# A change to a kernel

A Trainium2 kernel in Tile. Each change is traced through the code before it is run; then its result is given, and at the end why.

## The inputs

From the reference program:

~~~python
D_MODEL = 1024
BATCH = 1
SEQ = 4096
DEPTH = 1
N_MIXERS = 4
EPS = 1e-6
NEG = -1e30
BIG = 1e30
T5_BUCKETS = 32
T5_MAX_DIST = 128
ATTN_HEADS = 16
HEAD_DIM = D_MODEL // ATTN_HEADS
KV_HEADS = 4
GQA = ATTN_HEADS // KV_HEADS
Q_BLOCK = 128
SWA_WINDOW = 128
RWKV_HEAD = 64
RWKV_HEADS = D_MODEL // RWKV_HEAD
RWKV_LORA_W = 64
RWKV_LORA_A = 64
RWKV_GN_EPS = 64e-5
NSA_CMP_LEN = 32
NSA_CMP_STRIDE = 16
NSA_CMP_HIDDEN = 128
NSA_SEL_LEN = 64
NSA_TOPK = 16
NSA_WINDOW = 512
NSA_SEL_QCHUNK = 64
LRU_WIDTH = 1280
LRU_BLOCKS = 16
LRU_BLOCK = LRU_WIDTH // LRU_BLOCKS
LRU_C = 8.0
CONV_WIDTH = 4
kernel_name = "hybrid_swa_rwkv7_nsa_rglru_trunk"
~~~

The reference program's inputs, by name, type and shape:

~~~text
x: float32 [1, 4096, 1024]
t5_table: float32 [32, 16]
norm_g: float32 [1, 1024]
final_g: float32 [1024]
a_w_in: float32 [1, 1024, 2560]
a_sinks: float32 [1, 16]
a_w_out: float32 [1, 1024, 1024]
b_mu: float32 [0, 6, 1024]
b_w_in: float32 [0, 1024, 4096]
b_w0: float32 [0, 1024]
b_w1: float32 [0, 1024, 64]
b_w2: float32 [0, 64, 1024]
b_a0: float32 [0, 1024]
b_a1: float32 [0, 1024, 64]
b_a2: float32 [0, 64, 1024]
b_k_k: float32 [0, 1024]
b_k_a: float32 [0, 1024]
b_r_k: float32 [0, 16, 64]
b_lnx_w: float32 [0, 1024]
b_lnx_b: float32 [0, 1024]
b_w_out: float32 [0, 1024, 1024]
c_w_in: float32 [0, 1024, 3632]
c_cmp_pos_k: float32 [0, 32, 64]
c_cmp_k_w1: float32 [0, 2048, 128]
c_cmp_k_w2: float32 [0, 128, 64]
c_cmp_pos_v: float32 [0, 32, 64]
c_cmp_v_w1: float32 [0, 2048, 128]
c_cmp_v_w2: float32 [0, 128, 64]
c_w_out: float32 [0, 1024, 1024]
d_w_in: float32 [0, 1024, 2560]
d_conv_w: float32 [0, 4, 1280]
d_conv_b: float32 [0, 1280]
d_gate_a_w: float32 [0, 16, 80, 80]
d_gate_a_b: float32 [0, 1280]
d_gate_x_w: float32 [0, 16, 80, 80]
d_gate_x_b: float32 [0, 1280]
d_lambda: float32 [0, 1280]
d_w_out: float32 [0, 1280, 1024]
~~~

## The kernel

This version passes the check below.

~~~python
import math
from contextlib import ExitStack
import numpy as np
import concourse.bass as bass
import concourse.tile as tile
from concourse import mybir
from concourse._compat import with_exitstack
F32 = mybir.dt.float32
F16 = mybir.dt.float16
I32 = mybir.dt.int32
AF = mybir.ActivationFunctionType
OP = mybir.AluOpType
AX = mybir.AxisListType
T = 4096
D = 1024
H = 16
G = 4
HD = 64
P = 128
KC = D // P
TB = 256
NTB = T // TB
WIN = 128
BUCKETS = 32
MAX_DIST = 128
EPS = 1e-6
BIG = 1e34
SX = 2.0 ** 6
SW = 2.0 ** 6
SQ = 2.0 ** 4
SP = 2.0 ** 10
SY = 2.0 ** 2
SO = 2.0 ** 8
PROJ = SX * SW
SCORE = SQ * SQ * math.sqrt(HD)
YS = SY / (SQ * SP * 2.0 * PROJ)
def one_hot_buckets():
    exact = BUCKETS // 2
    hot = np.zeros((BUCKETS, 2 * WIN), np.float32)
    for y in range(2 * WIN):
        d = (WIN - 1 - y) % WIN
        b = d
        if d >= exact:
            b = exact + int(math.log(d / exact) / math.log(MAX_DIST / exact) * (BUCKETS - exact))
            b = min(b, BUCKETS - 1)
        hot[b, y] = 1.0
    return hot
@with_exitstack
def tile_swa_block(ctx, tc, x, t5, norm_g, final_g, w_in, sinks, w_out, hot, out):
    nc = tc.nc
    NQ, NKV = H * HD, G * HD
    const = ctx.enter_context(tc.tile_pool(name="const", bufs=1))
    work = ctx.enter_context(tc.tile_pool(name="work", bufs=1))
    psum = ctx.enter_context(tc.tile_pool(name="psum", bufs=1, space=bass.MemoryType.PSUM))
    dram = ctx.enter_context(tc.tile_pool(name="dram", bufs=1, space=bass.MemoryType.DRAM))
    def ps(tag, bufs, shape=(P, 512), dt=F32):
        return psum.tile(list(shape), dt, tag=tag, name=tag, bufs=bufs)
    gs = const.tile([P, KC], F32, name="gs")
    junk = const.tile([P, D], F16, name="junk")
    mhalf = const.tile([P, 1], F32, name="mhalf")
    nc.vector.memset(mhalf, -0.5)
    nc.scalar.activation(junk[:, 0:1], mhalf, AF.Square)
    xin = {}
    def load_x(tb, t):
        xin[tb, t] = work.tile([P, D], F32, tag="ld", name="xin", bufs=5)
        r0 = tb * TB + t * P
        nc.sync.dma_start(xin[tb, t], x[r0:r0 + P, :])
    load_x(0, 0)
    load_x(0, 1)
    nc.scalar.dma_start(gs, norm_g.rearrange("(c p) -> p c", p=P))
    GROUPS = {"q0": 0, "kv": NQ, "z0": NQ + 2 * NKV, "q1": 512, "z1": NQ + 2 * NKV + 512}
    wh = {n: const.tile([P, KC, 512], F16, name=f"wh_{n}") for n in GROUPS}
    wl = {n: const.tile([P, KC, 512], F16, name=f"wl_{n}") for n in GROUPS}
    def load_w(n, j):
        tag, bufs = (("ld", 5), ("ws", 4))[j % 2]
        st = work.tile([P, 2, 512], F32, tag=tag, name="wst", bufs=bufs)
        src = w_in[2 * j * P:(2 * j + 2) * P, GROUPS[n]:GROUPS[n] + 512]
        nc.sync.dma_start(st, src.rearrange("(c p) f -> p c f", p=P))
        return st
    def split_w(n, j, st):
        for a in range(2):
            kc = 2 * j + a
            g1 = gs[:, kc:kc + 1]
            if n[0] == "z":
                hv = wh[n][:, kc, :].rearrange("p (r g d) -> p g r d", g=2, d=HD)
                lv = wl[n][:, kc, :].rearrange("p (r g d) -> p g r d", g=2, d=HD)
                sv = st[:, a, :].rearrange("p (g r d) -> p g r d", g=2, d=HD)
                nc.scalar.activation(hv, sv, AF.Copy, scale=g1)
                for g in range(2):
                    nc.vector.scalar_tensor_tensor(lv[:, g], sv[:, g], g1, hv[:, g], op0=OP.mult, op1=OP.subtract)
            else:
                nc.scalar.activation(wh[n][:, kc, :], st[:, a, :], AF.Copy, scale=g1)
                nc.vector.scalar_tensor_tensor(wl[n][:, kc, :], st[:, a, :], g1, wh[n][:, kc, :],
                                               op0=OP.mult, op1=OP.subtract)
    STRASSEN = {
        1: (((0, 0, 1), (1, 1, 1)), ((0, 0, 1), (1, 1, 1)), ((0, 0, 1), (1, 1, 1))),
        2: (((1, 0, 1), (1, 1, 1)), ((0, 0, 1),), ((1, 0, 1), (1, 1, -1))),
        3: (((0, 0, 1),), ((0, 1, 1), (1, 1, -1)), ((0, 1, 1), (1, 1, 1))),
        4: (((1, 1, 1),), ((1, 0, 1), (0, 0, -1)), ((0, 0, 1), (1, 0, 1))),
        5: (((0, 0, 1), (0, 1, 1)), ((1, 1, 1),), ((0, 1, 1), (0, 0, -1))),
        6: (((1, 0, 1), (0, 0, -1)), ((0, 0, 1), (0, 1, 1)), ((1, 1, 1),)),
        7: (((0, 1, 1), (1, 1, -1)), ((1, 0, 1), (1, 1, 1)), ((0, 0, 1),)),
    }
    wos = {i: dram.tile([P, 4, 2, 512], F16, name=f"wos{i}") for i in STRASSEN}
    def combine(blocks, of):
        (a, b, _), *more = blocks
        if not more:
            return of(a, b)
        c, d, sign = more[0]
        s = work.tile([P, 512], F32, tag="sum", name="sum", bufs=2)
        nc.gpsimd.tensor_tensor(s, of(a, b), of(c, d), op=OP.add if sign > 0 else OP.subtract)
        return s
    def load_wo(c):
        st = []
        for gp in range(2):
            w = work.tile([P, D], F32, tag="ld", name="wst", bufs=5)
            for g in range(2):
                h = (2 * gp + g) * 4 + c
                nc.sync.dma_start(w[g * HD:(g + 1) * HD, :], w_out[h * HD:(h + 1) * HD, :])
            st.append(w)
        return st
    def split_wo(c, i, st):
        s = combine(STRASSEN[i][1], lambda gp, eh: st[gp][:, eh * 512:(eh + 1) * 512])
        w = work.tile([P, 2, 512], F16, tag="op", name="wo", bufs=4)
        nc.scalar.activation(w[:, 0], s, AF.Copy, scale=SO)
        nc.vector.scalar_tensor_tensor(w[:, 1], s, SO, w[:, 0], op0=OP.mult, op1=OP.subtract)
        nc.sync.dma_start(wos[i][:, c], w)
    ji = const.tile([P, P], I32, name="ji")
    nc.gpsimd.iota(ji, pattern=[[1, P]], base=0, channel_multiplier=-1)
    ident = const.tile([P, P], F32, name="ident")
    nc.vector.tensor_scalar(ident, ji, 0.0, None, op0=OP.is_equal)
    ident16 = const.tile([P, P], F16, name="ident16")
    nc.vector.tensor_copy(ident16, ident)
    own_m = const.tile([P, P], F16, name="own_m")
    nc.vector.tensor_scalar(own_m, ji, 0.0, None, op0=OP.is_ge)
    prev_m = const.tile([P, P], F16, name="prev_m")
    nc.vector.tensor_scalar(prev_m, ji, 0.0, None, op0=OP.is_lt)
    ij = const.tile([P, HD], I32, name="ij")
    for a in range(2):
        nc.gpsimd.iota(ij[a * HD:(a + 1) * HD], pattern=[[-1, HD]], base=0, channel_multiplier=1)
    sel = const.tile([P, HD], I32, name="sel")
    nc.vector.tensor_scalar(sel, ij, 0.0, None, op0=OP.is_ge)
    pre = const.tile([P, 2, P], F32, name="pre")
    nc.vector.memset(pre[:, 0, HD:], -BIG)
    nc.vector.memset(pre[:, 1, :HD], 0.0)
    for r in range(2):
        nc.vector.tensor_scalar(pre[:, r, r * HD:(r + 1) * HD], ij, 0.0, -BIG, op0=OP.is_lt, op1=OP.mult)
    nc.vector.tensor_scalar(gs, gs, SW, None, op0=OP.mult)
    xs = {}
    def x_norm(tb, t):
        rs = work.tile([P, 1], F32, tag="rs", name="rs", bufs=2)
        nc.scalar.activation(junk, xin[tb, t], AF.Square, accum_out=rs)
        ms = work.tile([P, 1], F32, tag="ms", name="ms", bufs=2)
        nc.vector.tensor_scalar(ms, rs, 1.0 / (D * SX * SX), EPS / (SX * SX), op0=OP.mult, op1=OP.add)
        rr = work.tile([P, 1], F32, tag="rr", name="rr", bufs=2)
        nc.gpsimd.tensor_tensor(rr, ms, mhalf, op=OP.pow)
        xs[tb, t] = rr
    def x_scale(tb, t):
        if tb:
            nc.scalar.activation(xin[tb, t], xin[tb, t], AF.Copy, scale=xs[tb, t])
        else:
            nc.vector.tensor_scalar(xin[tb, t], xin[tb, t], xs[tb, t], None, op0=OP.mult)
    xT = {}
    def x_turn(tb, j):
        p = ps("tp", 2)
        pv = p.rearrange("p (c t) -> p c t", c=2)
        for a in range(2):
            for t in range(2):
                kc = 2 * j + a
                nc.tensor.transpose(pv[:, a, t * P:(t + 1) * P], xin[tb, t][:, kc * P:(kc + 1) * P], ident)
        d = work.tile([P, 2, 2, TB], F16, tag="xT", name="xT", bufs=6)
        nc.scalar.activation(d[:, :, 0, :], pv, AF.Copy)
        nc.vector.tensor_tensor(d[:, :, 1, :], pv, d[:, :, 0, :], op=OP.subtract)
        xT[tb, j] = d
    PASSES = ((0, 0), (0, 1), (1, 0))
    def wx(n, wi, kc, c):
        return (wh, wl)[wi][n][:, kc, c * P:(c + 1) * P]
    def xx(tb, xi, kc):
        return xT[tb, kc // 2][:, kc % 2, xi, :]
    def proj_t(tb, n, c, p, a):
        k = 0
        for kc in range(KC):
            for wi, xi in PASSES:
                nc.tensor.matmul(p[:, a * TB:(a + 1) * TB], wx(n, wi, kc, c), xx(tb, xi, kc),
                                 start=k == 0, stop=k == 23)
                k += 1
    Q, K, V, Z = {}, {}, {}, {}
    def evac_q(tb, gp, b, p):
        if b == 0:
            Q[tb, gp] = work.tile([P, 4, 8, HD], F16, tag=f"q{gp}", name="q", bufs=1)
        q = Q[tb, gp]
        pv = p.rearrange("p (c s i) -> p c s i", c=2, i=HD)
        for e in range(2):
            dst = q[0:HD, :, 4 * b + e:4 * b + e + 3:2, :].rearrange("p s c i -> p c s i")
            nc.scalar.activation(dst, pv[e * HD:(e + 1) * HD], AF.Copy, scale=SQ / PROJ)
        for e in range(2):
            for c in range(2):
                h = 4 * b + 2 * c + e
                nc.vector.scalar_tensor_tensor(q[HD:, :, h, :], pv[e * HD:(e + 1) * HD, c], SQ / PROJ,
                                               q[0:HD, :, h, :], op0=OP.mult, op1=OP.subtract)
    def evac_k(tb, p):
        k = work.tile([P, 2, G, P + TB], F16, tag="k", name="k", bufs=2)
        K[tb] = k
        if tb == 0:
            nc.vector.memset(k[:, :, :, 0:P], 0.0)
        else:
            nc.vector.tensor_copy(k[:, :, :, 0:P], K[tb - 1][:, :, :, TB:])
        pv = p.rearrange("p (c t) -> p c t", c=2)
        for e in range(2):
            src = pv[e * HD:(e + 1) * HD]
            hi, lo = k[0:HD, 0, e::2, P:], k[0:HD, 1, e::2, P:]
            nc.scalar.activation(hi, src, AF.Copy, scale=SQ / PROJ)
            nc.vector.scalar_tensor_tensor(lo, src, SQ / PROJ, hi, op0=OP.mult, op1=OP.subtract)
            nc.scalar.activation(k[HD:, 0, e::2, P:], src, AF.Copy, scale=SQ / PROJ)
            nc.vector.tensor_copy(k[HD:, 1, e::2, P:], lo)
    def proj_v(tb, t, p):
        k = 0
        for kc in range(KC):
            for wi, xi in PASSES:
                nc.tensor.matmul(p[:, t * TB:(t + 1) * TB], xx(tb, xi, kc)[:, t * P:(t + 1) * P],
                                 (wh, wl)[wi]["kv"][:, kc, NKV:], start=k == 0, stop=k == 23)
                k += 1
    def evac_v(tb, p):
        v = work.tile([P, 2, 2, NKV], F16, tag="v", name="v", bufs=3)
        V[tb] = v
        pv = p.rearrange("p (t f) -> p t f", t=2)
        nc.scalar.activation(v[:, :, 0, :], pv, AF.Copy, scale=SQ / PROJ)
        nc.vector.scalar_tensor_tensor(v[:, :, 1, :], pv, SQ / PROJ, v[:, :, 0, :], op0=OP.mult, op1=OP.subtract)
    def evac_z(tb, gp, b, p):
        if b == 0:
            Z[tb, gp] = work.tile([P, 4, TB], F32, tag=f"z{gp}", name="z", bufs=1)
        z = Z[tb, gp][:, 2 * b:2 * b + 2, :].rearrange("p c t -> p (c t)")
        nc.scalar.activation(z, p, AF.Tanh, scale=0.5 / PROJ)
        nc.vector.scalar_tensor_tensor(z, z, 1.0, p, op0=OP.add, op1=OP.mult)
    bias = const.tile([P, H // 2, HD + P], F32, name="bias")
    sink = const.tile([P, G, 2, 2], F32, name="sink")
    gf = const.tile([P, D], F32, name="gf")
    def make_bias():
        th = const.tile([BUCKETS, H], F32, name="th")
        nc.sync.dma_start(th, t5)
        hb = const.tile([BUCKETS, 2 * WIN], F32, name="hb")
        nc.sync.dma_start(hb, hot)
        s1 = const.tile([P, H], F32, name="s1")
        nc.sync.dma_start(s1, bass.AP(tensor=sinks.tensor, offset=sinks.offset, ap=[[0, P], [1, H]]))
        pe = ps("tp", 2)
        nc.tensor.matmul(pe[:H, :2 * WIN], th, hb, start=True, stop=True)
        row = const.tile([H, 2 * WIN], F32, name="row")
        nc.vector.tensor_scalar(row, pe[:H, :2 * WIN], SCORE, None, op0=OP.mult)
        scr = dram.tile([H, HD, 2 * WIN], F32, name="scr")
        nc.sync.dma_start(scr, row[:, None, :].to_broadcast([H, HD, 2 * WIN]))
        for e in range(2):
            src = bass.AP(tensor=scr.tensor, offset=scr.offset + e * HD * 2 * WIN + HD - 1,
                          ap=[[2 * WIN - 1, HD], [2 * HD * 2 * WIN, H // 2], [1, HD + P]])
            nc.sync.dma_start(bias[e * HD:(e + 1) * HD], src)
        nc.sync.dma_start(gf, bass.AP(tensor=final_g.tensor, offset=final_g.offset, ap=[[0, P], [1, D]]))
        s4 = s1.rearrange("p (g c e) -> p g c e", g=G, c=2)
        for e in range(2):
            for r in range(2):
                nc.vector.tensor_scalar(sink[e * HD:(e + 1) * HD, :, r, :], s4[e * HD:(e + 1) * HD, :, :, e], SCORE,
                                        None, op0=OP.mult)
    class Pair:
        def __init__(self, tb, gp, t):
            self.tb, self.gp, self.t = tb, gp, t
            self.first = tb == 0 and t == 0
            self.s, self.c, self.m, self.l, self.es, self.ph, self.po, self.pp = ({} for _ in range(8))
        def scores(self, e, r):
            g = 2 * self.gp + e
            q, k = Q[self.tb, self.gp], K[self.tb]
            s = ps("s", 2, (P, 2, 256))
            for hp in range(2):
                lhs = q[:, 2 * self.t + r, 4 * e + 2 * hp:4 * e + 2 * hp + 2, :].rearrange("p h i -> p (h i)")
                for hl in range(2):
                    if r == 0:
                        rhs = k[:, hl, g, self.t * P:self.t * P + 3 * HD]
                    else:
                        a = k[:, hl, g, self.t * P + 3 * HD:self.t * P + 4 * HD]
                        rhs = bass.AP(tensor=a.tensor, offset=a.offset, ap=[a.ap[0], [-HD, 3], [1, HD]])
                    nc.tensor.matmul(s[:, hp, 0:3 * HD], lhs, rhs, start=hl == 0, stop=hl == 1)
            self.s[e, r] = s
        def post(self, e, r):
            g, s = 2 * self.gp + e, self.s.pop((e, r))
            if r == 0:
                self.c[e] = work.tile([P, 4, P], F32, tag="c", name="c", bufs=2)
                self.m[e] = work.tile([P, 4], F32, tag="m", name="m", bufs=3)
            dst, src = (s[:, :, 0:HD], s[:, :, 2 * HD:3 * HD]) if r == 0 else (s[:, :, 2 * HD:3 * HD], s[:, :, 0:HD])
            nc.vector.copy_predicated(dst, sel[:, None, :].to_broadcast([P, 2, HD]), src)
            for hp in range(2):
                u = 2 * r + hp
                b = bias[:, 2 * g + hp, (1 - r) * HD:(1 - r) * HD + P]
                sv = s[:, hp, r * HD:r * HD + P]
                cu = self.c[e][:, u, :]
                if self.first:
                    nc.vector.tensor_tensor(cu, sv, b, op=OP.add)
                    sv, b = cu, pre[:, r, :]
                nc.vector.tensor_tensor_reduce(out=cu, in0=sv, in1=b, scale=1.0, scalar=-3e38, op0=OP.add,
                                               op1=OP.max, accum_out=self.m[e][:, u:u + 1])
        def exps(self, e):
            g = 2 * self.gp + e
            sk = sink[:, g].rearrange("p r c -> p (r c)")
            mx = work.tile([P, 4], F32, tag="mx", name="mx", bufs=3)
            nc.vector.tensor_tensor(mx, self.m[e], sk, op=OP.max)
            nm = work.tile([P, 4], F32, tag="nm", name="nm", bufs=3)
            nc.vector.tensor_scalar(nm, mx, -1.0 / SCORE, None, op0=OP.mult)
            dd = work.tile([P, 4], F32, tag="dd", name="dd", bufs=3)
            nc.vector.tensor_tensor(dd, sk, mx, op=OP.subtract)
            self.l[e] = work.tile([P, 4], F32, tag="l", name="l", bufs=3)
            for u in range(4):
                cu = self.c[e][:, u, :]
                nc.scalar.activation(cu, cu, AF.Exp, bias=nm[:, u:u + 1], scale=1.0 / SCORE,
                                     accum_out=self.l[e][:, u:u + 1])
            es = work.tile([P, 4], F32, tag="es", name="es", bufs=3)
            nc.scalar.activation(es, dd, AF.Exp, scale=1.0 / SCORE)
            self.es[e] = es
        def halves(self, e):
            ls = work.tile([P, 4], F32, tag="ls", name="ls", bufs=3)
            nc.vector.tensor_tensor(ls, self.l[e], self.es[e], op=OP.add)
            rl = work.tile([P, 4], F32, tag="rl", name="rl", bufs=3)
            nc.vector.reciprocal(rl, ls)
            c = self.c[e]
            nc.vector.tensor_tensor(c, c, rl[:, :, None].to_broadcast([P, 4, P]), op=OP.mult)
            ph = work.tile([P, 2, 4, P], F16, tag="ph", name="ph", bufs=2)
            nc.scalar.activation(ph[:, 0], c, AF.Copy, scale=SP)
            nc.vector.scalar_tensor_tensor(ph[:, 1].rearrange("p u j -> p (u j)"), c.rearrange("p u j -> p (u j)"), SP,
                                           ph[:, 0].rearrange("p u j -> p (u j)"), op0=OP.mult, op1=OP.subtract)
            self.ph[e] = ph
        def turn(self, e):
            p = ps("tp", 2).bitcast(F16).rearrange("p (l h q) -> p l h q", l=2, h=4)
            for l in range(2):
                for u in range(4):
                    r, hp = divmod(u, 2)
                    nc.tensor.transpose(p[:, l, 2 * hp:2 * hp + 2, r * HD:(r + 1) * HD], self.ph[e][:, l, u, :], ident16)
            self.po[e] = work.tile([P, 8, P], F16, tag=f"po{e}", name="po", bufs=1)
            p8 = p.rearrange("p l h q -> p (l h) q")
            nc.vector.tensor_tensor(self.po[e], p8, own_m[:, None, :].to_broadcast([P, 8, P]), op=OP.mult)
            if not self.first:
                self.pp[e] = work.tile([P, 8, P], F16, tag=f"pp{e}", name="pp", bufs=1)
                nc.vector.tensor_tensor(self.pp[e], p8, prev_m[:, None, :].to_broadcast([P, 8, P]), op=OP.mult)
        def values(self):
            o = ps("o", 1)
            tb, t = self.tb, self.t
            todo = [(self.po, V[tb], t)]
            if not self.first:
                todo.append((self.pp, V[tb] if t else V[tb - 1], 1 - t))
            n = 3 * len(todo)
            k = 0
            for w, v, vt in todo:
                for vi, pi in PASSES:
                    for e in range(2):
                        g = 2 * self.gp + e
                        nc.tensor.matmul(o[e * HD:(e + 1) * HD, :], v[:, vt, vi, g * HD:(g + 1) * HD],
                                         w[e][:, 4 * pi:4 * pi + 4, :].rearrange("p h q -> p (h q)"),
                                         start=k == 0, stop=k == n - 1)
                    k += 1
            self.o = o
        def gate(self):
            y = work.tile([P, 512], F32, tag=f"y{self.gp}{self.t}", name="y", bufs=1)
            z = Z[self.tb, self.gp][:, :, self.t * P:(self.t + 1) * P]
            nc.vector.scalar_tensor_tensor(y.rearrange("p (h q) -> p h q", h=4),
                                           self.o.rearrange("p (h q) -> p h q", h=4), YS, z, op0=OP.mult, op1=OP.mult)
            Y[self.tb, self.t, self.gp] = y
    Y = {}
    R = {}
    def load_r(tb, t):
        R[tb, t] = work.tile([P, D], F32, tag="ld", name="res", bufs=5)
        r0 = tb * TB + t * P
        nc.sync.dma_start(R[tb, t], x[r0:r0 + P, :])
    YO, WO = {}, {}
    def load_s(i):
        for j in range(2):
            WO[i, j] = work.tile([P, 2, 2, 512], F16, tag="ws", name="ws", bufs=4)
            nc.sync.dma_start(WO[i, j], wos[i][:, 2 * j:2 * j + 2])
    def split_y(tb, i):
        s = combine(STRASSEN[i][0], lambda t, gp: Y[tb, t, gp])
        YO[i] = work.tile([P, 2, 512], F16, tag="op", name="yo", bufs=4)
        nc.scalar.activation(YO[i][:, 0], s, AF.Copy)
        nc.vector.tensor_tensor(YO[i][:, 1], s, YO[i][:, 0], op=OP.subtract)
    def product(i, p):
        k = 0
        for c in range(4):
            for wi, yi in PASSES:
                nc.tensor.matmul(p, YO[i][:, yi, c * P:(c + 1) * P], WO[i, c // 2][:, c % 2, wi, :],
                                 start=k == 0, stop=k == 11)
                k += 1
    def add_product(tb, i, p):
        (t, eh, _), *more = STRASSEN[i][2]
        r = R[tb, t][:, eh * 512:(eh + 1) * 512]
        if more:
            m = work.tile([P, 512], F32, tag="mc", name="mc", bufs=2)
            nc.scalar.activation(m, p, AF.Copy, scale=1.0 / (SY * SO))
        nc.vector.scalar_tensor_tensor(r, p, 1.0 / (SY * SO), r, op0=OP.mult, op1=OP.add)
        if more:
            t, eh, sign = more[0]
            r = R[tb, t][:, eh * 512:(eh + 1) * 512]
            nc.gpsimd.tensor_tensor(r, r, m, op=OP.add if sign > 0 else OP.subtract)
    def out_norm(tb, t):
        r = R[tb, t]
        ss = work.tile([P, 1], F32, tag="ss", name="ss", bufs=2)
        nc.scalar.activation(junk, r, AF.Square, accum_out=ss)
        ms = work.tile([P, 1], F32, tag="oms", name="oms", bufs=2)
        nc.vector.tensor_scalar(ms, ss, 1.0 / D, EPS, op0=OP.mult, op1=OP.add)
        rr = work.tile([P, 1], F32, tag="orr", name="orr", bufs=2)
        nc.gpsimd.tensor_tensor(rr, ms, mhalf, op=OP.pow)
        R[tb, t, "rr"] = rr
    def out_store(tb, t):
        r = R[tb, t]
        nc.vector.scalar_tensor_tensor(r, r, R[tb, t, "rr"], gf, op0=OP.mult, op1=OP.mult)
        r0 = tb * TB + t * P
        nc.sync.dma_start(out[r0:r0 + P, :], r)
    SLOTS = 28
    total = SLOTS * (NTB + 1) + 24
    first = [[] for _ in range(total)]
    before = [[] for _ in range(total)]
    main = [[] for _ in range(total)]
    after = [[] for _ in range(total)]
    def at(where, s, f, *a):
        where[s].append(lambda: f(*a))
    banks = {}
    def filler(s, key, f, evac):
        def go(a):
            if a == 0:
                banks[key] = ps("pj", 3)
            f(banks[key], a)
        at(main, s[0], go, 0)
        at(main, s[1], go, 1)
        at(before, s[1] + 1, lambda: evac(banks.pop(key)))
    def whole(s, f, evac):
        def go():
            banks[s] = ps("pj", 3)
            f(banks[s])
        at(main, s, go)
        at(before, s + 1, lambda: evac(banks.pop(s)))
    PLAN = {"q0": (0, 2), "k": (4,), "v": (6,), "z0": (8, 10), "q1": (14, 17), "z1": (20, 23),
            "pairs": (14, 21, 28, 35), "out": {6: 40, 3: 41, 2: 44, 5: 47, 1: 50, 4: 53, 7: 54}, "res": 36}
    LAST = {"q0": (0, 2), "k": (4,), "v": (6,), "q1": (8, 10), "z0": (12, 14), "z1": (23, 25),
            "pairs": (11, 15, 19, 23), "out": {3: 27, 6: 28, 2: 30, 4: 31, 1: 32, 5: 34, 7: 35}, "res": 27}
    FIRST = dict(PLAN, out={6:45,3:46,2:47,5:49,1:50,4:53,7:54})
    NEXT_TO_LAST = dict(PLAN, out={6: 44, 3: 45, 2: 46, 4: 47, 1: 48, 5: 49, 7: 50})
    for tb in range(NTB):
        s0 = SLOTS * tb
        plan = {0: FIRST, NTB - 1: LAST, NTB - 2: NEXT_TO_LAST}.get(tb, PLAN)
        def two(n, f, evac):
            for b, s in enumerate(plan[n]):
                filler((s0 + s, s0 + s + 1), (n, tb, b), lambda p, a, b=b: f(b, p, a), lambda p, b=b: evac(b, p))
        for gp in range(2):
            q, z = f"q{gp}", f"z{gp}"
            two(q, lambda b, p, a, tb=tb, q=q: proj_t(tb, q, 2 * b + a, p, a),
                lambda b, p, tb=tb, gp=gp: evac_q(tb, gp, b, p))
            two(z, lambda b, p, a, tb=tb, z=z: proj_t(tb, z, 2 * b + a, p, a),
                lambda b, p, tb=tb, gp=gp: evac_z(tb, gp, b, p))
        two("k", lambda b, p, a, tb=tb: proj_t(tb, "kv", a, p, a), lambda b, p, tb=tb: evac_k(tb, p))
        two("v", lambda b, p, a, tb=tb: proj_v(tb, a, p), lambda b, p, tb=tb: evac_v(tb, p))
        for (gp, t), s in zip(((0, 0), (0, 1), (1, 1), (1, 0)), plan["pairs"]):
            pr = Pair(tb, gp, t)
            s += s0
            for i in range(4):
                at(after, s + i, pr.scores, *divmod(i, 2))
                at(first, s + i + 1, pr.post, *divmod(i, 2))
            at(first, s + 2, pr.exps, 0)
            at(first, s + 3, pr.halves, 0)
            at(first, s + 4, pr.exps, 1)
            at(first, s + 5, pr.halves, 1)
            at(first, s + 5, pr.turn, 0)
            at(first, s + 7, pr.turn, 1)
            at(first, s + 9, pr.values)
            at(first, s + 9, pr.gate)
        for i, s in plan["out"].items():
            s += s0
            at(before, s - 5, load_s, i)
            at(before, s - 2, split_y, tb, i)
            whole(s, lambda p, i=i: product(i, p), lambda p, i=i, tb=tb: add_product(tb, i, p))
        s = s0 + max(plan["out"].values()) + 1
        for t in range(2):
            at(before, s0 + plan["res"], load_r, tb, t)
            at(before, s, out_norm, tb, 1 - t)
            at(before, s + 1, out_store, tb, 1 - t)
        if tb + 1 < NTB:
            for t in range(2):
                at(before, s0 + (10 if tb else 4), load_x, tb + 1, t)
                at(before, s0 + (12 if tb else 9), x_norm, tb + 1, t)
                at(before, s0 + (14 if tb else 10), x_scale, tb + 1, t)
            for j in range(4):
                at(before, s0 + (18, 19, 25, 27)[j], x_turn, tb + 1, j)
    order = [(n, j) for n in ("q0", "kv", "z0", "q1", "z1") for j in range(4)]
    for t in range(2):
        x_norm(0, t)
        x_scale(0, t)
    staged = [(n, j, load_w(n, j)) for n, j in order[:3]]
    for j in range(4):
        x_turn(0, j)
    for n, j, w in staged:
        split_w(n, j, w)
    for n, j in order[3:8]:
        split_w(n, j, load_w(n, j))
    for i, (n, j) in enumerate(order[8:]):
        at(before, 1 + i, lambda n=n, j=j: split_w(n, j, load_w(n, j)))
    at(before, 4, make_bias)
    wo = {}
    for c in range(4):
        at(before, 20 + 5 * c, lambda c=c: wo.update({c: load_wo(c)}))
        for i in STRASSEN:
            at(before, 20 + 1 + 5 * c + i // 2, lambda c=c, i=i: split_wo(c, i, wo[c]))
    for s in range(total):
        for fs in (first[s], before[s], main[s], after[s]):
            for f in fs:
                f()
_INS = ["x", "t5_table", "norm_g", "final_g", "a_w_in", "a_sinks", "a_w_out"]
def kernel(**inputs):
    import concourse.bacc as bacc
    from concourse.bass_utils import run_bass_kernel_spmd
    nc = bacc.Bacc("TRN2", target_bir_lowering=False, num_devices=1, dynamic_dma_scratch_size=1024)
    arrays, args = {}, []
    def give(name, a):
        a = np.ascontiguousarray(a)
        arrays[name] = a
        args.append(nc.dram_tensor(name, a.shape, mybir.dt.from_np(a.dtype), kind="ExternalInput").ap())
    shapes = {"x": (T, D), "norm_g": (D,), "a_w_in": (D, -1), "a_sinks": (H,), "a_w_out": (D, D)}
    for n in _INS:
        a = np.asarray(inputs[n])
        give(f"in_{n}", a.reshape(shapes[n]) if n in shapes else a)
    give("in_hot", one_hot_buckets())
    args.append(nc.dram_tensor("out_0", (T, D), F32, kind="ExternalOutput").ap())
    with tile.TileContext(nc, schedule_with_timeline_sim=True) as tc:
        tile_swa_block(tc, *args)
    r = run_bass_kernel_spmd(nc, [arrays], core_ids=[0])
    return np.asarray(r.results[0]["out_0"]).reshape(1, T, D)
~~~

## The check

Each version is built for the chip and then run in the instruction-level simulator with its race detector on. The run must end, and the outputs must be finite and agree with the reference within bounds. A version can fail by a data race, a semaphore race, a deadlock, NaN or inf, wrong values, a read of memory that it has not written, or a refusal by the build. The simulator fills memory that was never written with NaN and refuses most reads of bytes that still belong to an earlier tile. Tile gives a tile its slot at its first write; tiles of one tag take their slots in the order in which the code first writes them, while other ready work may be reordered; a deadlock over slots is found when the kernel is built. The race detector takes semaphore waits and drains, with what follows from them, as order. Queue order serves between TensorE's matmuls and transposes, except in the row-tile case below; on another engine it does not order a compute instruction's write after an earlier compute instruction's read, whatever the distance. It also counts as data races, when nothing orders them, two engines on one PSUM bank and 32-partition quadrant, reads included; two matmuls from different row tiles of one tiling mode into one bank and quadrant; and two Pool instructions in which different Q7 cores both read or both write the same 16 partitions, the cores being counted from each operand's start partition. A wait on an engine's compute instruction covers its earlier compute instructions. Most reads of SBUF or PSUM bytes last written under another tensor's name are refused, padding included.

## Change 1, to the kernel above

~~~diff
--- before.py
+++ after.py
@@ -433,7 +433,7 @@
             "pairs": (14, 21, 28, 35), "out": {6: 40, 3: 41, 2: 44, 5: 47, 1: 50, 4: 53, 7: 54}, "res": 36}
     LAST = {"q0": (0, 2), "k": (4,), "v": (6,), "q1": (8, 10), "z0": (12, 14), "z1": (23, 25),
             "pairs": (11, 15, 19, 23), "out": {3: 27, 6: 28, 2: 30, 4: 31, 1: 32, 5: 34, 7: 35}, "res": 27}
-    FIRST = dict(PLAN, out={6:45,3:46,2:47,5:49,1:50,4:53,7:54})
+    FIRST = dict(PLAN, out={6:50,3:51,2:52,5:53,1:54,4:55,7:56})
     NEXT_TO_LAST = dict(PLAN, out={6: 44, 3: 45, 2: 46, 4: 47, 1: 48, 5: 49, 7: 50})
     for tb in range(NTB):
         s0 = SLOTS * tb
@@ -496,9 +496,9 @@
     at(before, 4, make_bias)
     wo = {}
     for c in range(4):
-        at(before, 20 + 5 * c, lambda c=c: wo.update({c: load_wo(c)}))
+        at(before, 22 + 6 * c, lambda c=c: wo.update({c: load_wo(c)}))
         for i in STRASSEN:
-            at(before, 20 + 1 + 5 * c + i // 2, lambda c=c, i=i: split_wo(c, i, wo[c]))
+            at(before, 22 + 1 + 6 * c + i // 2, lambda c=c, i=i: split_wo(c, i, wo[c]))
     for s in range(total):
         for fs in (first[s], before[s], main[s], after[s]):
             for f in fs:
~~~

### Trace

1. The diff, hunk by hunk.
 - `FIRST` moves block 0's seven output products from slots 45, 46, 47, 49, 50, 53, 54 to 50..56. This shifts `load_s` (tag "ws"), `split_y` ("sum", "op"), `product` (PSUM "pj") and `add_product`, and also `out_norm`/`out_store`.
 - `load_wo(c)` moves from slots 20, 25, 30, 35 to 22, 28, 34, 40. It touches tag "ld".
 - `split_wo(c, i)` moves to 23 + 6c + i//2, so c = 3 runs at slots 41..44. It touches "sum", "op" and DRAM `wos`.

2. Is `wos` read before it is written? The last `split_wo` is at slot 44 (i = 6, 7). The first `load_s` is `load_s(6)` at 50 - 5 = 45. In code order every write comes first, so the DRAM dependence points the right way.

3. Do the later `split_y` calls meet the next block's `gate`? Block 1's first pair starts at 28 + 14 = 42 and gates at 51, in `first`, writing tag "y00" with bufs=1. `split_y(0, 5)` at 51 (`before`) and `split_y(0, 1)` at 52 read `Y[0,0,0]`, the previous tile of that tag. The new tile gets its slot only after all accessors of the old one, so the gate must wait for those two reads. They need "sum" and "op" slots, and what frees these does not read block 1's gate. On its own this is a delay, provided the products can run.

4. Tag "ld", bufs=5, in code order around the move. `x` of block 1 (slot 4) is done at `x_turn(1, 3)`, slot 27. wo0 takes two tiles at 22, wo1 two at 28, wo2 two at 34 (last used at 38). Then `load_r(0, t)` takes two at slot 36 (`"res": 36`), `load_x(2, t)` takes two at 28 + 10 = 38, and `load_wo(3)` takes two at 40. Before the change wo3 stood at 35, ahead of R; now it stands behind R and x(2).

5. Which tiles can free a slot for wo3's second tile? Once wo2 goes, the five slots hold R[0,0], R[0,1], xin[2,0], xin[2,1] and wo3's gp = 0 tile. The gp = 1 tile needs R or xin(2) released.

6. Can R be released? R[0,t] ends at `out_store`, after all seven block-0 products. Each product reads `WO[i, 1]`, loaded from `wos[i][:, 2:4]`, which includes c = 3. `split_wo(3, 1)` combines (0,0) and (1,1), so it reads the missing gp = 1 tile. R therefore waits on wo3.

7. Can xin(2) be released? It needs all of `x_turn(2, j)`, at slots 46, 47, 53, 55. Tag "xT" has bufs=6: four tiles of block 1 plus j = 0 and 1 of block 2. j = 2 needs a block-1 xT tile released, and every block-1 projection reads those, the last being z1 b = 1 at slots 51 and 52.

8. Can z1 b = 1 run early? Its "pj" bank is first written after product 6's (slot 50) and product 3's (slot 51, placed in `main` during tb = 0, hence ahead of tb = 1's filler). Three banks exist, but first writes of one tag keep code order, so z1 b = 1 waits for product 6's first matmul.

9. Can product 6 start? It reads `YO[6]`, tag "op", first written in `split_y(0, 6)` at slot 48. Ahead of it in "op" are the c = 3 `wo` tiles of slots 41..44, whose first, i = 1, is written from the sum that reads wo3's gp = 1 tile. i = 6 and i = 2 need only gp = 0, yet they stand behind i = 1 in "op". So `YO[6]` cannot get its first write.

10. The chain closes: wo3's gp = 1 tile waits for xin(2) or R. xin(2) waits for xT(1), which waits for z1 b = 1, then product 6, then `YO[6]`, then `wo` i = 1 of c = 3, then the gp = 1 tile. The R branch returns to the same tile. Reordering ready work breaks no link, since each is a data read or the first-write order of one tag.

11. Remaining places: DRAM and SBUF growth is nil, and no operand or engine changes. Step 3's delay is harmless beside this.

12. The strongest finding is the slot cycle on "ld", certain on every schedule under the first-write order. It would be met when the kernel is built, before any value could be compared. The forecast is a deadlock.

Verdict before the run: it deadlocks (chance of passing: 4 in 100).

### Result

The version passed the check.

## Why change 1 passed

A near version produced NaN or inf:

~~~text
NonfiniteError: wos6_91 has 131072 nan elements, 50%
~~~

From that version to this one:

~~~diff
--- before.py
+++ after.py
@@ -497,7 +497,7 @@
     wo = {}
     for c in range(4):
-        at(before, 26 + 5 * c, lambda c=c: wo.update({c: load_wo(c)}))
+        at(before, 22 + 6 * c, lambda c=c: wo.update({c: load_wo(c)}))
         for i in STRASSEN:
-            at(before, 26 + 1 + 5 * c + i // 2, lambda c=c, i=i: split_wo(c, i, wo[c]))
+            at(before, 22 + 1 + 6 * c + i // 2, lambda c=c, i=i: split_wo(c, i, wo[c]))
     for s in range(total):
         for fs in (first[s], before[s], main[s], after[s]):
~~~

The place most easily broken is the DRAM hand-over through `wos`: `load_s(i)` must follow, in code order, the last `nc.sync.dma_start(wos[i][:, c], w)`. Tile derives dependences from traced accesses, so a read traced before the write gets no edge to it.

Here `22 + 1 + 6 * c + i // 2` gives slot 44 for c = 3, i = 6 and 7. Product 6 is at 50, and `at(before, s - 5, load_s, i)` puts its load at 45: one slot to spare.

In the near version, `26 + 1 + 5 * c + i // 2` gives slot 45 for that write. Both entries are in `before[45]`. The loop over `tb` registers `load_s(6)` first; the `split_wo` entries are appended later. `load_s(6)` with j = 1 therefore reads `wos[6][:, 2:4]` with c = 2 written and c = 3 not. That read covers 128 × 2 × 2 × 512 = 262144 elements. The message's 131072 NaN elements, 50%, match the c = 3 half of that read of `wos6`.

The deciding rule is trace order in the code, confirmed by the message. The pass shows that the supposed "ld" slot cycle does not hold; the link that fails is the one from xin(2) to xT(1), as the hindsight sets out.

On a chip. No chip run of this version is shown, and a pass in the simulator leaves that open.

The trace in hindsight. Step 10 went wrong: "The chain closes". It made a certainty of a chain running through four tags, "ld", "xT", "pj" and "op". The slot numbers recount correctly, and wo3 does stand behind R and x(2). The build nevertheless finished, and the near version, with wo3 at 41, also behind `load_x(2, t)` at 38, reached the simulator.

The false link is in step 7. In `x_turn` the transposes alone read `xin`, and they write the PSUM tile `ps("tp", 2)`; the "xT" tile gets its slot only at the later `nc.scalar.activation(d[:, :, 0, :], pv, AF.Copy)`. So xin(2) can be released while j = 2 and j = 3 still wait for "xT" slots: j = 2 stays in one "tp" bank, and the other serves block 1's `turn` at slot 54 and then j = 3. That `turn` needs `values` at slot 51 but not the `gate` there, so it needs nothing from wo3. Step 10's link "xin(2) waits for xT(1)" fails, and wo3's gp = 1 tile gets its slot from xin(2).

Step 12's "certain on every schedule" falls with it. Step 2 was right and closed the real risk: writes end at 44, the load is at 45. It did not check order inside one slot, where `load_s` is registered before `split_wo`; that order makes the single slot of margin necessary.

To carry over. When a staged DRAM write and its reload are moved in a slot table, compute the last write slot and first read slot, and for equal slots compare the order in which the entries are registered.
